# A change to a kernel

A Trainium2 kernel in raw Bass. Each change is traced through the code before it is run; then its result is given, and at the end why.

## The inputs

From the reference program:

~~~python
D_MODEL = 1024
BATCH = 1
SEQ = 512
DEPTH = 2
HEAD_DIM = 64
BLOCK = 128
A_HEADS = 8
A_KV = 2
WINDOW = 128
B_HEADS = 8
B_KV = 2
GRID_W = 64
C_WIDTH = 512
C_GROUPS = 4
C_GROUP_DIM = C_WIDTH // C_GROUPS
CHUNK = 128
N_BRANCH = 3
BRANCH_WIDTH = 512
ROPE_THETA = 10000.0
MEM_LEN = 256
X_HEADS = 4
X_HEAD_DIM = 128
X_WIDTH = X_HEADS * X_HEAD_DIM
D_FF = 2816
CONV_W = 3
ALPHA = (2 * DEPTH) ** 0.25
BETA = (8 * DEPTH) ** -0.25
LN_EPS = 1e-5
RMS_EPS = 1e-6
A_Q_W = A_HEADS * HEAD_DIM
A_KV_W = A_KV * HEAD_DIM
B_Q_W = B_HEADS * HEAD_DIM
B_KV_W = B_KV * HEAD_DIM
IN_SIZES = (A_Q_W, A_KV_W, A_KV_W, B_Q_W, B_KV_W, B_KV_W, 2 * C_WIDTH, N_BRANCH * D_MODEL)
D_IN = sum(IN_SIZES)
N_EVEN = (DEPTH + 1) // 2
N_ODD = DEPTH // 2
EPS = 1e-6
A_HEADS_2 = 4
A_WIDTH = D_MODEL // 2
HEAD_DIM_2 = A_WIDTH // A_HEADS_2
IDX_HEADS = 16
IDX_DIM = 64
TOPK_MAX = 256
Q_BLOCK = 128
ROPE_THETA_2 = 500000.0
POOL_WINDOWS = (2, 4, 8, 16)
B_WIDTH = D_MODEL - A_WIDTH
IN_AB = sum(AB_SIZES)
def setup_inputs(seed=0):
    out = dict(first_inputs(seed))
    for name, value in second_inputs(seed + 1).items():
        if name != "x":
            out[name + "_2"] = value
    return out
def setup_inputs(seed=0):
    import zlib
    import numpy as np
    out = dict(_drawn_inputs(seed))
    spreads = {}
    factors = {'b_gate': 3.674,
     'a_sink': 8.0,
     'b_q_gain': 8.0,
     'b_k_gain': 8.0,
     'c_ln_g': 7.98,
     'c_ln_b': 7.997,
     'c_bs': 8.0,
     'f_conv_b': 4.037,
     'norm_cross_2': 8.0,
     'norm_mem_2': 5.796,
     'a_q_norm_2': 8.0,
     'a_k_norm_2': 8.0,
     'conv_b_in_2': 5.536,
     'conv_dw_b_2': 3.269,
     'conv_ln_b_2': 6.31,
     'cross_q_norm_2': 8.0,
     'cross_k_norm_2': 8.0}
    for name, (base, spread) in spreads.items():
        noise = np.random.default_rng([zlib.crc32(name.encode()), seed]).standard_normal(out[name].shape)
        drawn = base * np.exp(spread * noise) if base else spread * noise
        out[name] = __import__('jax').numpy.asarray(drawn.astype(out[name].dtype))
    for name, factor in factors.items():
        out[name] = (out[name] * factor).astype(out[name].dtype)
    return out
~~~

## The kernel

This version passes the check below. Parts that the changes do not touch are left out, as marked.

~~~python
import numpy as np
import concourse.bass as bass
from concourse import mybir
from contextlib import ExitStack
F32 = mybir.dt.float32
F32R = mybir.dt.float32r
ALU = mybir.AluOpType
ACT = mybir.ActivationFunctionType
AX = mybir.AxisListType
S = 512
D = 1024
NT = 4
# ... lines 13 to 37 left out
MIXER2, CONVMOD = 6, 9
NRAW = 3
NR = 5
LOOK = 4
HEAD = 4
TAIL = 3
LEAD = 1
LEADT = 1
NU = 14480
PEC = (3, 4, 5, 6, 7)
SHIFTS = 9
SEMS = (
    "mm", "pe_at", "w_hi", "x_hi", "act_ev", "w_lo", "x_lo", "dve_ev", "pool_ev",
    "d_w0", "d_w1", "d_w2", "d_xt0", "d_xt1", "d_xt2", "d_xt3",
# ... lines 52 to 58 stand in the diff
class Events:
    def __init__(self, known, handles):
        self.known, self.handles = known, handles
        self.at, self.n = {}, dict.fromkeys(SEMS, 0)
    def up(self, sem, *names, by=1):
        self.n[sem] += by
        for name in names:
            assert name not in self.at, name
            self.at[name] = (sem, self.n[sem])
        return self.handles[sem], by
    def __getitem__(self, name):
# ... lines 70 to 78 left out
    def wait_ge(self, handle, value):
        if value and self.seen.get(str(handle), 0) < value:
            self.seen[str(handle)] = value
            if self.e is not DRY:
                self.e.wait_ge(handle, value)
# ... lines 84 to 107 left out
class Seven:
    def __init__(self, si, ph, pairs):
        self.si, self.ph, self.pairs = si, ph, tuple(pairs)
# ... lines 111 to 123 left out
def drive(*gens):
    live = [[g, r] for g, r in gens]
    while live:
        for item in list(live):
            for _ in range(item[1]):
                try:
                    next(item[0])
# ... lines 131 to 133 left out
def together(*gens):
    live = list(gens)
    while live:
        for g in list(live):
            try:
                next(g)
# ... lines 140 to 142 left out
def beside(main, *others):
    for _ in main:
        for g, r in others:
            for _ in range(r):
                next(g, None)
def chain(*fs):
    for f in fs:
        yield from f()
class Script:
    def __init__(self, plan):
# ... lines 153 to 162 left out
        self.raws = [j for j, d in enumerate(self.units) if d[0] != "seven"]
        self.raw = {j: r for r, j in enumerate(self.raws)}
    def add(self, *item):
        self.items.append(item)
    def take(self):
        b, before = self.free.pop(0)
# ... lines 169 to 173 left out
    def prefetch(self, i):
# ... lines 175 to 177 left out
        while self.split < min(i + 1 + LOOK, self.rel + NR, len(units)):
            if units[self.split][0] == "seven":
                _, F, q, c = units[self.split]
# ... lines 181 to 192 left out
    def gemm(self, G, evac, head=False, tail=None, fine=False):
        G.grp = [self.take() for _ in range(G.nout)]
        outs = list(range(G.nout))
        steps, q = [], min(HEAD, G.nu)
        if head:
            groups = [((0,), (0, 1)), ((1,), (2, 3))] if G.orient == "F" else [((t,), (t,)) for t in range(NT)]
            for n, (part, tiles) in enumerate(groups):
# ... lines 200 to 220 left out
        last = {s[0]: j for j, s in enumerate(steps)}
        for j, s in enumerate(steps):
# ... lines 223 to 228 left out
            if s[0] == "held":
                while self.held:
# ... lines 231 to 238 left out
            if ks[-1] == G.nk - 1 and part in (None, 1) and tail is None:
                for o in os_:
                    evac(o)
# ... lines 242 to 245 left out
    def ev(self, G):
        def evac(o):
            self.add("ev", G, o)
            self.give(G.grp[o])
        return evac
    def step_rest(self, n=1):
        for _ in range(n):
            if self.rest:
# ... lines 254 to 258 left out
                elif kind == "ln":
# ... lines 260 to 262 left out
    def rests(self):
        while self.rest:
# ... lines 265 to 268 left out
    def turn_upto(self, t):
        while any(kind == "turn" and tt <= t for kind, _, tt in self.rest):
# ... lines 271 to 282 left out
    def norm(self, si, t):
        if si <= 5:
            self.add("ln", si, t)
        if si >= 5:
            self.add("rms", si, t)
    def residual(self, si, name, idx, nk, op, norm=True, first=True, base=0):
        for hf in range(2):
            pieces = ((name, idx, hf * 512, hf * 512 + 512),)
            G = Gemm(si, "res", (hf, first, norm), nk, pieces, op, "T", 4, base=base)
            if not (norm and hf == 1):
                yield from self.gemm(G, self.ev(G))
                continue
            if si == 11:
                for t in range(NT):
                    self.add("store", 0, t)
                def last(t):
                    self.add("ev", G, t)
                    self.give(G.grp[t])
                    self.add("store", 1, t)
                yield from self.gemm(G, None, tail=last)
                continue
            self.last_res = G
            def tail(t):
# ... lines 306 to 310 left out
                else:
                    late = [("ln", si, 2), ("turn", si, 2), ("norm", si, 3)] if si in (2, 5) else \
                        [("ln", si, 2), ("norm", si, 3), ("turn", si, 2)]
                    self.rest = [("turn", si, 1)] + late + [("turn", si, 3)]
            yield from self.gemm(G, None, tail=tail)
# ... lines 316 to 335 left out
    def last_pairs(self, si, name, l):
# ... lines 337 to 351 left out
        def finish(t):
            if si == 11:
                for hf, G in enumerate(halves):
                    self.add("ev", G, t)
                    self.give(G.grp[t])
                    self.add("store", hf, t)
# ... lines 358 to 368 left out
        for t in range(2):
            part(t, 1)
            finish(t)
# ... lines 372 to 408 left out
    def attend(self, A, put, hold=False):
        n = len(A.items)
        grp, later, no = {}, [], 0
# ... lines 412 to 463 left out
    def mixer1(self, l):
# ... lines 465 to 483 left out
        def projB():
# ... lines 485 to 488 left out
            yield from self.gemm(G, self.ev(G), fine=True)
            G = Gemm(si, "v", l, 8, (("w_in", l, 2048, 2560),), "x", "T", 4)
            yield from self.gemm(G, self.ev(G), fine=True)
            while "sg" not in flag:
                yield
            for mgp in range(2):
                yield from gate(0, mgp)
            while "mg" not in flag:
                yield
            for mgp in range(2):
                yield from merge(0, mgp)
            for mgp in range(2):
                yield from gate(1, mgp)
        def last():
            for mgp in range(2):
                yield from merge(1, mgp, False)
            for mgp in range(2):
                yield from gate(2, mgp, False)
                for step, _ in enumerate(merge(2, mgp, False)):
# ... lines 508 to 516 left out
        def proA():
            for t in range(NT):
                self.add("rope", l, "A", t)
                yield
                turn("A", t)
        def proB():
            while "gotB" not in flag or "u" not in flag:
                yield
            for n in range(NT + 3):
                if 2 <= n <= NT + 1:
                    self.add("rope", l, "B", n - 2)
                if 1 <= n <= NT:
                    self.add("head_scale", l, n - 1)
                if n < NT:
                    self.add("head_norm", l, n)
# ... lines 532 to 536 left out
        def chunks():
            for t in range(NT):
                self.add("chunk_ln", l, t)
# ... lines 540 to 554 left out
        for _ in range(len(AA.items)):
            for steps in (first, normed, pb):
                next(steps, None)
        for _ in range(6):
            for steps in (first, second, pb):
                next(steps, None)
        flag.add("mg")
        for n, _ in enumerate(second):
            if n % 3 < 2:
                next(pb, None)
# ... lines 565 to 572 left out
    def cross1(self, l):
        si = 3 * l + CROSS
        self.add("gb_loads", si)
        G = Gemm(si, "xk", l, 8, (("x_wkv", l, 0, 512),), "mem", "F", 4, width=256)
        self.step_rest()
        for _ in self.gemm(G, self.ev(G)):
            self.step_rest()
        G = Gemm(si, "xv", l, 8, (("x_wkv", l, 512, 1024),), "mem", "T", 2)
        for _ in self.gemm(G, self.ev(G)):
# ... lines 582 to 587 left out
    def ffn(self, si, l):
# ... lines 589 to 591 left out
        up, down = ("f_w_up", "f_w_down") if one else (None, "ffn_w_down_2")
# ... lines 593 to 600 left out
        def made(pair, seven=None, per=(0, 0, 0, 0), loads={}):
            for step, _ in enumerate(ups(2 * pair)):
                if step in loads:
                    self.add("down_load", *loads[step], l)
# ... lines 605 to 609 left out
                for _ in range(per[step] if seven else 0):
                    next(seven, None)
# ... lines 612 to 614 left out
        F = [Seven(si, ph, range(3 * ph, 3 * ph + 3)) for ph in range(3)]
# ... lines 616 to 618 left out
        for ph in range(2):
            products, pair = self.seven(F[ph]), 3 * ph + 3
            made(pair, products, (0, 4, 4, 2))
            made(pair + 1, products, (2, 2, 0, 0), {n + 2: (F[ph + 1], F[ph], pair + n) for n in range(2)})
            made(pair + 2, loads={0: (F[ph + 1], F[ph], pair + 2)})
# ... lines 624 to 626 left out
        for _ in products:
            if self.soon:
                self.add(*self.soon.pop(0))
        while self.soon:
            self.add(*self.soon.pop(0))
        drive((self.last_pairs(si, down, l), 1))
    def mixer2(self):
# ... lines 634 to 637 left out
        def part(kind, tag, c0, c1, orient="T", nout=4, head=False, count=None):
# ... lines 639 to 641 left out
            def evac(o):
# ... lines 643 to 645 left out
            return self.gemm(G, evac, head=head)
        def queries(cg):
            for t in range(NT):
                while n_iq[cg] <= t:
# ... lines 650 to 659 left out
        def keys():
            while not n_ik[0]:
                yield
            for kind in ("ik_back", "ik_turn"):
# ... lines 664 to 666 left out
                for _ in range(3):
                    yield
        def scores(cg):
            while cg not in turned:
# ... lines 671 to 687 left out
        def choose():
            for group in ((1,), (2, 3)):
                while any(t not in scored for t in group):
# ... lines 691 to 698 left out
        def project():
            for which in range(2):
                yield from part("mq", which, which * 512, which * 512 + 512, count=n_q)
            yield from part("mu", 0, 1536, 2048, count=n_u)
            while 0 not in pro:
                yield
            yield from part("mv", 0, 1024, 1536)
        def turns():
            while len(scored) < NT:
                yield
            steps = [(which, t) for which in range(2) for t in range(NT)]
            for n in range(len(steps) + 4):
                if n < len(steps):
                    while n_q[steps[n][0]] < NT:
# ... lines 713 to 724 left out
        def pools():
            while n_u[0] < NT:
# ... lines 727 to 743 left out
        for _ in products:
            for steps, n in ((side, 3 if 0 in turned and len(scored) < NT else 2), (chooser, 7 if len(pro) == 2 else 3), (pool, 1)):
                for _ in range(n):
                    next(steps, None)
        beside(side, (chooser, 2))
        A = Att(("M", 0), si, 4, 128, 512, lambda t: (0, t + 1))
        def gated():
            steps = self.attend(A, self.put(A))
            for t, _ in A.items:
                while t not in picked:
                    yield
                yield next(steps)
            yield from steps
        drive((gated(), 1), (pool, 1), (chooser, 2))
        self.resid2(si, "w_out_ab_2", 0, "m2", True)
    def resid2(self, si, name, idx, op, mem):
        for n, _ in enumerate(self.residual(si, name, idx, 8, op)):
            if mem and n == 0:
                self.add("mem2_load", si + 1)
            if mem and n == 4:
                self.add("mem2_split", si + 1)
                self.add("mem2_low", si + 1)
    def convmod(self):
        si = CONVMOD
        gain = ("n_mix", 8)
        ready = set()
        def proj():
            for m in (0, 2, 4, 6):
# ... lines 772 to 775 left out
                def evac(o, m=m, ev=ev):
                    ev(o)
                    if o >= 2:
                        ready.add(m + o - 2)
                yield from self.gemm(G, evac, head=m == 0)
            self.last_cin = G
        def convs():
            for pair in ((0, 1), (2,)):
                while any(m not in ready for m in pair):
                    yield
                if 7 in ready:
# ... lines 787 to 789 left out
                for j in range(30):
                    self.add("conv", pair, j)
                    n += len(pair)
                    if n >= (4 if 7 not in ready else 6):
                        n = 0
                        yield
            self.add("conv_join", 2)
        def on_pe():
            while 0 not in ready:
                yield
            self.add("mem2_load", si + 1)
            self.add("tz_load", 0)
            yield
            yield
            self.add("mem2_split", si + 1)
# ... lines 805 to 832 stand in the diff
        self.add("conv_start")
        drive((proj(), 1), (convs(), 1), (on_pe(), 1))
        later = []
        self.add("c2_loads", 1)
        ahead = self.cross2_raw(1, 0, True, later)
        def fill(n):
            for _ in range(n):
                next(ahead, None)
        self.add("conv_mean", self.conv_g, 2, False, False)
        self.add("conv_mean", self.conv_g, 6, False, False)
        fill(2)
# ... lines 844 to 870 left out
        for evac in later:
            evac()
        self.resid2(si, "conv_w_out_2", 0, "conv", False)
    def cross2_raw(self, l, j, fine=False, later=None):
        si = 6 + 3 * l + CROSS
        name, op, n, gain = (("cross_wk_2", "mem", 2, "n_mem") if j < 2 else ("cross_wq_2", "x", 4, "n_cross"))
        G = Gemm(si, "craw", (l, j), 8, ((name, l, j % 2 * 512, j % 2 * 512 + 512),), op, "T", n, gain=(gain, l * 8))
        ev = self.ev(G)
        def evac(o):
            ev(o)
            self.got[l, j] = o + 1
        return self.gemm(G, evac if later is None else lambda o: later.append(lambda: evac(o)), fine=fine)
    def cross2(self, l):
        si = 6 + 3 * l + CROSS
        gm = ("n_mem", l * 8)
        if l == 0:
            self.add("c2_loads", l)
        def keys(j):
            for t in range(2):
                while self.got[l, j] <= t:
                    yield
                self.add("c_norm", l, j, t)
            for _ in range(3):
# ... lines 894 to 897 left out
        def queries(j):
            for t in range(NT):
                while self.got[l, j] <= t:
# ... lines 901 to 907 left out
        def values(cg):
            G = Gemm(si, "cval", (l, cg), 8, (("cross_wv_2", l, cg * 512, cg * 512 + 512),), "mem", "T", 2, gain=gm)
            return self.gemm(G, self.ev(G))
        def memory():
            if l == 0:
                yield from self.cross2_raw(l, 0)
            yield from self.cross2_raw(l, 1)
            yield from values(0)
        both = chain(lambda: keys(0), lambda: keys(1))
        beside(memory(), (both, 1), (self.rests(), 1))
        self.turn_upto(NT)
        drive((self.cross2_raw(l, 2), 1), (both, 1))
        drive((self.cross2_raw(l, 3), 1), (queries(2), 1))
        drive((values(1), 1), (queries(3), 1))
        A = Att(("C", l), si, 4, 256, 256, lambda t: (0, 2), group=2)
# ... lines 923 to 929 stand in the diff
        self.parked = nc.dram_tensor("park", (S, D), F32, kind="Internal").ap()
        self.hs = nc.dram_tensor("phase_in", (len(PEC), 128, S), F32, kind="Internal").ap()
        self.ys = nc.dram_tensor("phase_out", (len(PEC), 128, S), F32, kind="Internal").ap()
        sb = lambda n, s, d=F32: ctx.enter_context(nc.sbuf_tensor(n, s, d))
        self.x = sb("x", [128, NT, D])
        self.xh, self.xl = sb("xh", [128, 8, S], F32R), sb("xl", [128, 8, S], F32R)
        self.ah, self.al = sb("ah", [128, 12, S], F32R), sb("al", [128, 12, S], F32R)
        self.wr = sb("wr", [128, NRAW, 1024])
        self.wh, self.wl = sb("wh", [128, NR, 1024], F32R), sb("wl", [128, NR, 1024], F32R)
        self.gb = sb("gb", [128, 2, D])
        self.cst, self.par = sb("cst", [128, NCST]), sb("par", [128, NPAR])
# ... lines 941 to 997 left out
        self.hT = u(0, 3 * 542).rearrange("p (k s) -> p k s", k=3)
        self.hP = [u(1626 + 512 * q, 512) for q in range(len(PEC))]
        self.ph = [u(12016 + 544 * q, 544).rearrange("p (g t) -> p g t", g=4) for q in range(2)]
        self.halo = u(12016, 1088).rearrange("p (g t) -> p g t", g=8)[:, :, 0:8]
        self.yst = [u(13104 + 512 * q, 512) for q in range(2)]
# ... lines 1003 to 1047 left out
    def mraw(self, si):
        return self.mraws2[si == CONVMOD + 1]
# ... lines 1050 to 1078 left out
def rope_views(m, br, t):
# ... lines 1080 to 1083 left out
    src, dst = v(m.qk3[br][:, t, :]), v(m.ro[br][t % 2])
    tmp = [m.tmp[br][:, q * 320:(q + 1) * 320].rearrange("p (h g f) -> p h g f", h=10, g=g) for q in range(4)]
    cos, sin = bc(m.c("cos" + br)[:, t * 32:t * 32 + 32]), bc(m.c("sin" + br)[:, t * 32:t * 32 + 32])
    return src[:, :, :, 0, :], src[:, :, :, 1, :], dst[:, :, :, 0, :], dst[:, :, :, 1, :], tmp, cos, sin
def tensor_program(m, sc, ev, pe):
# ... lines 1089 to 1095 left out
    def mm(G, u, outs, part, fin):
# ... lines 1097 to 1102 left out
        for o in outs:
# ... lines 1104 to 1108 left out
            for kk, k in enumerate(G.ks(u)):
                xh, xl, kb = m.xh, m.xl, k
                if G.op == "x":
                    if G.si == 0:
                        pe.wait_ge(*ev["xt", k])
                    else:
                        for t in tiles:
                            pe.wait_ge(*ev["xs", G.si, t, k // 4 * 4])
                elif G.op == "mg":
                    pe.wait_ge(*ev["merged", G.si, k])
                elif G.op == "mem":
                    pe.wait_ge(*ev["mem", G.si])
# ... lines 1121 to 1151 left out
                for q, (lw, rw) in enumerate(seq):
# ... lines 1153 to 1160 left out
    def smm(F, q, c):
        j = F.slot[q, c]
        pe.wait_ge(*ev["w_lo", j])
        for tt in range(2):
# ... lines 1165 to 1168 left out
            if q in AFTER:
                pe.wait_ge(*ev["sev", F.si, F.ph, AFTER[q], tt])
            for kk, pair in enumerate(F.chunks[c]):
# ... lines 1172 to 1176 left out
                for n, (lw, rw) in enumerate(((hh, wh), (hh, wl), (hl, wh))):
                    i = pe.e.matmul(ps[:, :], lw, rw, start=g not in opened, stop=whole and n == 2, skip_group_check=True)
                    opened.add(g)
            names = [("grp7", F.si, F.ph, q, tt)] if whole else []
# ... lines 1181 to 1184 left out
    def turn_x(si, t, j, g):
        ps = begin(g)
        pe.wait_ge(*ev["d_cst"])
        src = m.slot(si, t) if si >= 6 else m.x[:, t, :]
        pe.wait_ge(*ev["xn" if si >= 6 else "ln", si, t])
        for q in range(4):
            i = pe.e.transpose(ps[:, tile(q)], src[:, tile(j + q)], ident)
        i.then_inc(*ev.up("pe_at", ("grp", g), ("turned", si, t, j)))
    def qk_turn(l, br, t, part, g):
        ps = begin(g)
        pe.wait_ge(*ev["d_cst"])
        src = m.kd[br][t % 2] if part else m.ro[br][t % 2]
# ... lines 1197 to 1202 left out
        for q in range(n):
            i = pe.e.transpose(ps[:, tile(q)], src[:, tile(q)], ident)
        i.then_inc(*ev.up("pe_at", ("grp", g), ("qk_turned", l, br, t, part)))
    def qk(A, i, g):
# ... lines 1207 to 1231 left out
        for q, (lw, rw) in enumerate(pairs):
            ins = pe.e.matmul(ps[:, 0:w], lw, rw, start=q == 0, stop=q == len(pairs) - 1)
        ins.then_inc(*ev.up("pe_at", ("grp", g)))
    def pt(A, i, g):
# ... lines 1236 to 1238 left out
        src = m.pbuf(A, i)
        n = src.shape[-1] // 128
        for q in range(n):
            ins = pe.e.transpose(ps[:, tile(q)], src[:, tile(q)], ident)
        ins.then_inc(*ev.up("pe_at", ("grp", g), ("p_turned", A.name, i)))
    def pv(A, i, g):
# ... lines 1245 to 1251 left out
        src = m.ptbuf(A, i)
# ... lines 1253 to 1268 left out
    def oput(A, t, c, no, g):
# ... lines 1270 to 1272 left out
        src = m.obuf(A, no)
# ... lines 1274 to 1276 left out
    def chunk(l, c, g):
        ps = begin(g)
        pe.wait_ge(*ev["d_ws", l])
        for n in range(NT):
            pe.wait_ge(*ev["chunk_ln", l, n])
# ... lines 1282 to 1318 left out
    def pool_sum(c, g):
        ps = begin(g)
        pe.wait_ge(*ev["d_band"])
        for t in range(NT):
            pe.wait_ge(*ev["mu", t])
            src = m.mut[:, t, tile(c)]
# ... lines 1325 to 1336 left out
    def conv_pe(ch, q, g, bank):
        if g == 0:
            begin(bank)
            pe.wait_ge(*ev["phase_in", ch])
# ... lines 1341 to 1345 left out
        i.then_inc(*ev.up("pe_at", ("tz_used", n), *([("grp", bank), ("phase_used", q)] if g == 3 else [])))
    def conv_mean(g, ch, start, stop):
# ... lines 1348 to 1350 left out
        pe.wait_ge(*ev["conv_y", ch])
# ... lines 1352 to 1356 left out
        for ch in range(8):
# ... lines 1358 to 1379 left out
    does = dict(mm=mm, smm=smm, turn_x=turn_x, qk_turn=qk_turn, qk=qk, pt=pt, pv=pv, oput=oput, chunk=chunk, iq_turn=iq_turn,
# ... lines 1381 to 1385 left out
def scalar_program(m, sc, ev, act):
# ... lines 1387 to 1395 left out
    def split_seven(j):
        _, F, q, c = sc.units[j]
# ... lines 1398 to 1439 left out
    def rms(si, t):
        ss, rs = m.st[:, 240 + t:241 + t], m.st[:, 244 + t:245 + t]
        if si == 5:
            act.wait_ge(*ev["ln", si, t])
# ... lines 1444 to 1465 left out
    def mem2_split(si):
# ... lines 1467 to 1473 left out
    def head_norm(l, t):
# ... lines 1475 to 1526 left out
    def evac(G, o):
# ... lines 1528 to 1596 left out
        elif G.kind == "cin" and o < 2:
# ... lines 1598 to 1600 left out
            if m0 >= 4:
                act.wait_ge(*ev["hT", m0 - 4 + o])
            act.e.activation(m.th[(m0 + o) % 4], ps[:, :], ACT.Tanh, bias=m.hbc[:, m0 + o:m0 + o + 1], scale=0.5) \
                .then_inc(*ev.up("act_ev", done, ("th", m0 + o)))
        elif G.kind == "craw":
# ... lines 1606 to 1613 left out
            src = ps[:, :] if on_act or j < 2 else m.craw(l, j)[:, o, :]
# ... lines 1615 to 1666 left out
    def conv_pe_ev(ch, q, bank):
        ps = psum(bank)
        if q >= 2:
            act.wait_ge(*ev["d_ys", q - 2])
# ... lines 1671 to 1673 left out
        i.then_inc(*ev.up("act_ev", ("free", bank), ("conv_ps", ch)))
    def conv_var(g):
        for ch in range(8):
# ... lines 1677 to 1692 left out
    does = dict(xt=xt, split=split, hid_hi=hid_hi, turn_x=turn_x, rms=rms, merged=merged, mem_load=mem_load, mem2_split=mem2_split,
                head_norm=head_norm, qk_turn=qk_turn, qk=qk, pt=pt, on=on, oput=oput, chunk=chunk, ev=evac,
# ... lines 1695 to 1699 left out
def vector_program(m, sc, ev, dve):
# ... lines 1701 to 1714 left out
    def split_seven(j):
        _, F, q, c = sc.units[j]
# ... lines 1717 to 1757 left out
    def sev(F, q, tt):
        ps = bk[sc.bank[F.home[HOME[q]][tt]]]
        dve.wait_ge(*ev["grp7", F.si, F.ph, q, tt])
# ... lines 1761 to 1763 left out
        for n, (half, hf) in enumerate(PART[q]):
            t = 2 * half + tt
            xs = m.x[:, t, hf * 512:hf * 512 + 512]
# ... lines 1767 to 1791 left out
    def turn_x(si, t, j, g):
        ps = bk[sc.bank[g]]
        dve.wait_ge(*ev["xs_hi", si, t, j])
        dve.e.tensor_tensor(m.xl[:, j:j + 4, tile(t)], four(ps), m.xh[:, j:j + 4, tile(t)].bitcast(F32), ALU.subtract) \
            .then_inc(*ev.up("x_lo", ("free", g), ("xs", si + 1, t, j)))
    def ln(si, t):
# ... lines 1798 to 1809 left out
        dve.e.scalar_tensor_tensor(x, x, rs, m.gb[:, 1, :], ALU.mult, ALU.add) \
            .then_inc(*ev.up("dve_ev", ("ln", si, t)))
# ... lines 1812 to 1815 left out
    def mem_split(si):
        dve.wait_ge(*ev["mem_hi", si])
        dve.e.tensor_tensor(m.meml, m.mraw(si).rearrange("p (k s) -> p k s", k=8), m.memh.bitcast(F32), ALU.subtract) \
            .then_inc(*ev.up("x_lo", ("mem", si)))
# ... lines 1820 to 1822 left out
    def head_norm(l, t):
# ... lines 1824 to 1826 left out
    def head_scale(l, t):
# ... lines 1828 to 1831 left out
    def rope(l, br, t):
        x1, x2, d1, _, tmp, cos, sin = rope_views(m, br, t)
# ... lines 1834 to 1926 left out
    def chunk_ln(l, t):
# ... lines 1928 to 1939 left out
        dve.e.scalar_tensor_tensor(x, x, rs, m.lb, ALU.mult, ALU.add).then_inc(*ev.up("dve_ev", ("chunk_ln", l, t)))
# ... lines 1941 to 1954 left out
    def evac(G, o):
        g = G.grp[o]
        done = ("free", g)
        if G.kind == "res":
            hf, first, norm = G.tag
            xs = m.x[:, o, hf * 512:hf * 512 + 512]
# ... lines 1961 to 1968 left out
            else:
                dve.e.tensor_tensor(xs, xs, ps[:, :], ALU.add).then_inc(*ev.up("dve_ev", done, name))
            if G.si < 6 and norm and hf == 0:
                own()
                dve.e.bn_stats(m.st[:, o * 16:o * 16 + 6], xs).then_inc(*ev.up("dve_ev"))
# ... lines 1974 to 2026 left out
        elif G.kind == "cin":
# ... lines 2028 to 2032 left out
            else:
                ps = psum(g)
                dve.wait_ge(*ev["th_half", f])
                if f < 3:
                    i = dve.e.scalar_tensor_tensor(m.hT[:, f, 30:542], ps[:, :], m.p("cv_bin", f, 1), th, ALU.add, ALU.mult)
                else:
                    i = dve.e.scalar_tensor_tensor(m.in_time(m.hP[f - 3]), m.by_four(ps[:, :]), m.p("cv_bin", f, 1),
                                                   m.by_four(th), ALU.add, ALU.mult)
                i.then_inc(*ev.up("dve_ev", done, ("hT", f)))
# ... lines 2042 to 2063 left out
    def rope_in_place(src, nh, half, cs, t, scratch, *names):
        cos = m.c("cos" + cs)[:, t * half:t * half + half].unsqueeze(1).broadcast_to([128, nh, half])
        sin = m.c("sin" + cs)[:, t * half:t * half + half].unsqueeze(1).broadcast_to([128, nh, half])
        v, n = heads(src, nh), nh * half
# ... lines 2068 to 2141 left out
    def conv_start():
# ... lines 2143 to 2145 left out
        dve.e.memset(m.hT[:, :, 0:30], 0.0).then_inc(*ev.up("dve_ev", "conv_zero"))
    def conv0(pair):
        dve.wait_ge(*ev["conv_zero"])
        for ch in pair:
            dve.wait_ge(*ev["hT", ch])
            dve.e.tensor_scalar(m.cacc[ch], m.hT[:, ch, 30:542], m.p("dw_w", ch * 31 + 30, 1), m.p("dw_b", ch, 1),
                                ALU.mult, ALU.add).then_inc(*ev.up("dve_ev", ("conv_at", ch, 0)))
        if len(pair) == 1:
            dve.e.tensor_scalar(m.ysum, m.hT[:, ch, 0:512], m.p("dw_w", ch * 31, 1), None, ALU.mult) \
                .then_inc(*ev.up("dve_ev", ("conv_at", ch, 1)))
    def conv(pair, j):
        if len(pair) == 1 and j == 0:
            return
        for ch in pair:
# ... lines 2160 to 2162 left out
            names = [at, ("conv_y", ch)] if j == 29 and len(pair) == 2 else [at]
            taps, w = m.hT[:, ch, j:j + 512], m.p("dw_w", ch * 31 + j, 1)
# ... lines 2165 to 2169 left out
    def conv_join(ch):
        own()
        dve.e.tensor_tensor(m.in_time(m.y[:, ch, :]), m.by_four(m.cacc[ch]), m.by_four(m.ysum), ALU.add) \
            .then_inc(*ev.up("dve_ev", ("conv_y", ch)))
# ... lines 2174 to 2178 left out
        for ch in range(8):
# ... lines 2180 to 2210 left out
    does = dict(xt=xt, split=split, comb=comb, hid_lo=hid_lo, combo=combo, sev=sev, turn_x=turn_x, ln=ln, merged=merged, mem_load=mem_split, mem2_low=mem_split,
                gate_bias=gate_bias, head_norm=head_norm, head_scale=head_scale, rope=rope, qk_turn=qk_turn, qk=qk, pt=pt, on=on, oput=oput,
                chunk_ln=chunk_ln, chunk=chunk, ev=evac, iq_rope=iq_rope, iq_turn=iq_turn, ik_back=ik_back,
# ... lines 2214 to 2217 left out
    for kind, *args in sc.items:
        if kind in does:
            does[kind](*args)
def gpsimd_program(m, sc, ev, pool):
# ... lines 2222 to 2230 left out
    def ln(si, t):
# ... lines 2232 to 2234 left out
    def rms(si, t):
        pool.wait_ge(*ev["ss", si, t])
        rstd(m.st[:, 244 + t:245 + t], m.st[:, 240 + t:241 + t], 1.0 / D, RMS_EPS, ("rs", si, t))
    def head_norm(l, t):
# ... lines 2239 to 2241 left out
    def head_scale(l, t):
# ... lines 2243 to 2250 left out
    def rope(l, br, t):
        x1, x2, _, d2, tmp, cos, sin = rope_views(m, br, t)
# ... lines 2253 to 2271 left out
    def chunk_ln(l, t):
# ... lines 2273 to 2275 left out
    def evac(G, o):
# ... lines 2277 to 2285 left out
        ch = mgp * 4 + o
# ... lines 2287 to 2290 left out
    def mem2_split(si):
        if si == CONVMOD + 1:
            return
        for t in range(2):
            pool.wait_ge(*ev["mss", si, t])
        rstd(m.mrs, m.mrs, 1.0 / D, RMS_EPS, ("mrs", si))
    def mq_norm(which, t):
        ss = m.mrow(which, t)
        pool.wait_ge(*ev["mq_sq", which, t])
        rstd(ss, ss, 1.0 / 128, RMS_EPS, ("mq_rs", which, t))
    def mq_scale(which, t):
        v = heads(m.mraws[which][:, t, :], 4)
        pool.wait_ge(*ev["mq_scaled", which, t])
# ... lines 2304 to 2314 stand in the diff
            does[kind](*args)
def sync_program(m, sc, ev, sp):
    ins = m.ins
    def weights(r):
        if r < len(sc.raws):
            _, nk, pieces, _ = sc.units[sc.raws[r]]
            n = nk * sum(p[3] - p[2] for p in pieces)
            sp.e.dma_start(m.wr[:, r % NRAW, 0:n], ins["wpk"][r, :, 0:n]) \
                .then_inc(*ev.up(f"d_w{r % NRAW}", ("d_w", sc.raws[r]), by=16))
    def down_load(F, before, pair, l):
        n = F.pairs.index(pair)
# ... lines 2326 to 2329 left out
        sp.e.dma_start(m.wd[:, n].rearrange("p b c -> p (b c)"), ins["wdn"][(F.si // 6 * 2 + l) * 9 + pair, :, :]) \
            .then_inc(*ev.up(f"d_sw{n}", ("d_sw", F.si, pair), by=16))
    def start():
        for q in range(8):
            sp.e.dma_start(m.u(q * 512, 512), ins["xT"][:, q * 512:q * 512 + 512]) \
                .then_inc(*ev.up(f"d_xt{q}", ("d_xt", q), by=16))
            if q < NRAW:
                weights(q)
        sp.e.dma_start(m.cst[:, :], ins["cst"]).then_inc(*ev.up("d_cst", "d_cst", by=16))
        sp.e.dma_start(m.par[:, :], ins["par"]).then_inc(*ev.up("d_par", "d_par", by=16))
# ... lines 2340 to 2345 left out
    def mix_loads(l):
        if l:
            sp.wait_ge(*ev["merge", l - 1, 2, 1, 3])
        sp.e.dma_start(m.gq, row("b_q_gain", l, 64)).then_inc(*ev.up("d_gain0", ("d_gain", ("B", l), 0), by=16))
        sp.e.dma_start(m.gk, row("b_k_gain", l, 64)).then_inc(*ev.up("d_gain1", ("d_gain", ("B", l), 1), by=16))
        sp.e.dma_start(m.sink, row("a_sink", l, 8)).then_inc(*ev.up("d_sink", ("d_sink", l), by=16))
    def park(l):
        if l:
            for t in range(NT):
                sp.wait_ge(*ev["ln", 3 * l - 1, t])
                sp.e.dma_start(m.parked[tile(t), :], m.x[:, t, :]).then_inc(*ev.up(f"d_park{t}", ("d_park", l, t), by=16))
    def gb_rows(si):
        l, n = si // 3, si % 3 + 1
        sp.e.dma_start(m.gb[:, 0, :], row(f"ln{n}_g", l, D)).then_inc(*ev.up("d_gb0", ("d_gb", si, 0), by=16))
        sp.e.dma_start(m.gb[:, 1, :], row(f"ln{n}_b", l, D)).then_inc(*ev.up("d_gb1", ("d_gb", si, 1), by=16))
    def chunk_loads(l):
        sp.wait_ge(*ev["qk_turned", l, "B", 3, 1])
        sp.wait_ge(*ev["o_turned", ("B", l), 3])
        sp.e.dma_start(m.lg, row("c_ln_g", l, 512)).then_inc(*ev.up("d_lg", ("d_lg", l), by=16))
        sp.e.dma_start(m.lb, row("c_ln_b", l, 512)).then_inc(*ev.up("d_lb", ("d_lb", l), by=16))
        sp.e.dma_start(m.bs, row("c_bs", l, 512)).then_inc(*ev.up("d_bs", ("d_bs", l), by=16))
        sp.e.dma_start(m.wsT, ins["wsT"][l, :, :]).then_inc(*ev.up("d_ws", ("d_ws", l), by=16))
        sp.wait_ge(*ev["pv", ("B", l), 31])
        gb_rows(3 * l)
    def gb_loads(si):
        sp.wait_ge(*ev["ln", si - 1, 3])
        gb_rows(si)
    def mem_load(si):
        sp.wait_ge(*ev["merge", si // 3, 2, 1, 3])
        sp.e.dma_start(m.mraw(si), ins["memT"]).then_inc(*ev.up("d_mem", ("d_mem", si), by=16))
    def back(l):
        sp.wait_ge(*ev["merged", 3 * l, 7])
        src = m.parked if l else ins["x"]
        for t in range(NT):
            if l:
                sp.wait_ge(*ev["d_park", l, t])
            sp.e.dma_start(m.x[:, t, :], src[tile(t), :]).then_inc(*ev.up(f"d_back{t}", ("d_back", l, t), by=16))
    def m2_loads():
        sp.wait_ge(*ev["xs", 6, 3, 4])
        sp.e.dma_start(m.mgain[0], row("a_q_norm_2", 0, 128)).then_inc(*ev.up("d_gain0", ("d_gain", ("M", 0), 0), by=16))
        sp.e.dma_start(m.mgain[1], row("a_k_norm_2", 0, 128)).then_inc(*ev.up("d_gain1", ("d_gain", ("M", 0), 1), by=16))
    def pool_loads():
        sp.wait_ge(*ev["causal", 3])
        sp.e.dma_start(m.pband, ins["pband"]).then_inc(*ev.up("d_band", "d_band", by=16))
        sp.e.dma_start(m.pw_, ins["pool_w_2"]).then_inc(*ev.up("d_pw", "d_pw", by=16))
    def mem2_load(si):
        if si == MIXER2 + 1:
            sp.wait_ge(*ev["pv", ("M", 0), 15])
        else:
            sp.wait_ge(*ev["xs", CONVMOD, 3, 4])
        sp.e.dma_start(m.mraw(si), ins["mem_2T"]).then_inc(*ev.up("d_mem", ("d_mem", si), by=16))
# ... lines 2397 to 2428 stand in the diff
        else:
            sp.wait_ge(*ev["mem", CONVMOD + 1])
            sp.wait_ge(*ev["d_ys", 4])
        sp.e.dma_start(m.cgain[0], row("cross_q_norm_2", l, 256)).then_inc(*ev.up("d_gain0", ("d_gain", ("C", l), 0), by=16))
        sp.e.dma_start(m.cgain[1], row("cross_k_norm_2", l, 256)).then_inc(*ev.up("d_gain1", ("d_gain", ("C", l), 1), by=16))
    def store(hf, t):
        a = slice(hf * 512, hf * 512 + 512)
        sp.wait_ge(*ev["res", 11, hf, t])
        sp.e.dma_start(m.out[tile(t), a], m.x[:, t, a]).then_inc(*ev.up(f"d_out{hf * 4 + t}", ("d_out", hf, t), by=16))
    def finish():
        for t in range(NT):
            sp.wait_ge(*ev["d_park", 1, t])
            for hf in range(2):
                sp.wait_ge(*ev["d_out", hf, t])
# ... lines 2443 to 2449 stand in the diff
def emit(nc, ins, out, sc):
    with ExitStack() as ctx:
        m = Mem(nc, ctx, ins, out)
        programs = [tensor_program, vector_program, scalar_program, gpsimd_program, sync_program]
        ev = Events(None, dict.fromkeys(SEMS))
        for f in programs:
            f(m, sc, ev, Engine(DRY))
        ev = Events(ev.at, {name: ctx.enter_context(nc.semaphore(name)) for name in SEMS})
        block = ctx.enter_context(nc.Block())
        @block.tensor
        def _(eng):
            tensor_program(m, sc, ev, Engine(eng))
        @block.vector
        def _(eng):
            vector_program(m, sc, ev, Engine(eng))
        @block.scalar
        def _(eng):
            scalar_program(m, sc, ev, Engine(eng))
        @block.gpsimd
        def _(eng):
            gpsimd_program(m, sc, ev, Engine(eng))
        @block.sync
        def _(eng):
# ... lines 2473 to 2499 left out
def bands():
    b = np.zeros((128, 4, 272), np.float32)
    j, t = np.arange(128)[:, None], np.arange(128)[None, :]
    for c, w in enumerate(POOL_W):
# ... lines 2504 to 2511 left out
def lay_out(inputs, plan):
# ... lines 2513 to 2520 left out
    a["memT"] = feature_major(g["mem"][0])
# ... lines 2522 to 2557 left out
    for j, (k0, nk, pieces, _) in enumerate(plan):
# ... lines 2559 to 2577 left out
def kernel(**inputs):
    import concourse.bacc as _bacc
    from concourse import mybir as _mybir
    from concourse.bass_utils import run_bass_kernel_spmd as _run
# ... lines 2582 to 2584 left out
    ins = {k: nc.dram_tensor("in_" + k, v.shape, _mybir.dt.float32, kind="ExternalInput").ap()
# ... lines 2586 to 2590 left out
~~~

## The check

Each version is built for the chip and then run in the instruction-level simulator with its race detector on. The run must end, and the outputs must be finite and agree with the reference within bounds. A version can fail by a data race, a semaphore race, a deadlock, NaN or inf, wrong values, a read of memory that it has not written, or a refusal by the build. The simulator fills memory that was never written with NaN and refuses most reads of bytes that still belong to an earlier tile.

## Change 1, to the kernel above

~~~diff
--- before.py
+++ after.py
@@ -52,7 +52,8 @@
     "d_xt4", "d_xt5", "d_xt6", "d_xt7", "d_par", "d_cst", "d_gain0", "d_gain1", "d_sink",
     "d_gb0", "d_gb1", "d_lg", "d_lb", "d_bs", "d_ws", "d_mem", "d_row0", "d_row1", "d_pw", "d_band",
     "d_back0", "d_back1", "d_back2", "d_back3", "d_park0", "d_park1", "d_park2", "d_park3",
-    "d_hs", "d_ph0", "d_ph1", "d_ys", "d_yb", "d_tz0", "d_tz1", "d_tz2", "d_tz3",
+    "d_hs0", "d_hs1", "d_hs2", "d_hs3", "d_hs4", "d_ph0", "d_ph1", "d_ys",
+    "d_yb0", "d_yb1", "d_yb2", "d_yb3", "d_yb4", "d_tz0", "d_tz1", "d_tz2", "d_tz3",
     "d_sw0", "d_sw1", "d_sw2",
     "d_out0", "d_out1", "d_out2", "d_out3", "d_out4", "d_out5", "d_out6", "d_out7",
 )
@@ -805,28 +806,42 @@
             self.add("mem2_low", si + 1)
             yield
             self.add("tz_load", 1)
-            for q, m in enumerate(PEC):
-                while m not in ready:
-                    yield
-                self.add("phase_put", m, q)
-                yield
-                if q < 2:
-                    self.add("phase_get", m, q)
-            self.add("tz_load", 2)
-            self.add("tz_load", 3)
-            for q, m in enumerate(PEC):
+            def block(q, m):
                 bank = self.take()
                 for g in range(4):
+                    n = 4 * q + g
                     self.add("conv_pe", m, q, g, bank)
-                    if 0 < 4 * q + g < 4 * len(PEC) - 3:
-                        self.add("tz_load", 4 * q + g + 3)
-                    if g % 2:
+                    later = n + 2 if n < 2 else n + 3
+                    if n != 2 and later < 4 * len(PEC):
+                        self.add("tz_load", later)
+                    if q == 0 or g % 2:
                         yield
                 self.add("conv_pe_ev", m, q, bank)
                 self.give(bank)
                 if q + 2 < len(PEC):
                     self.add("phase_get", PEC[q + 2], q + 2)
                 self.add("phase_out", m, q)
+            while 3 not in ready:
+                yield
+            self.add("phase_put", 3, 0)
+            self.add("phase_get", 3, 0)
+            for _ in range(4):
+                yield
+            early = block(0, 3)
+            for q, m in enumerate(PEC):
+                while m not in ready:
+                    next(early, None)
+                    yield
+                if q:
+                    self.add("phase_put", m, q)
+                if q == 1:
+                    self.add("phase_get", m, q)
+            yield from early
+            self.add("tz_load", 4)
+            self.add("tz_load", 5)
+            for q, m in enumerate(PEC):
+                if q:
+                    yield from block(q, m)
             self.conv_g = self.take()
             for n, ch in enumerate((0, 1, 3, 4, 5)):
                 self.add("conv_mean", self.conv_g, ch, n == 0, False)
@@ -923,7 +938,7 @@
         drive((self.attend(A, self.put(A), True), 1))
         self.resid2(si, "cross_wo_2", l, "att2", False)
 def tz_at(n):
-    return 1 + (n - 1) % 3 if n else 0
+    return n % 2 if n < 4 else (2, 3, 1)[(n - 4) % 3]
 class Mem:
     def __init__(self, nc, ctx, ins, out):
         self.ins, self.out = ins, out
@@ -2304,11 +2319,34 @@
         pool.wait_ge(*ev["d_gain", ("M", 0), which])
         pool.e.tensor_tensor(v, v, m.mgain[which].unsqueeze(1).broadcast_to([128, 4, 128]), ALU.mult) \
             .then_inc(*ev.up("pool_ev", ("mq_gain", which, t)))
+    def phase_put(ch, q):
+        pool.wait_ge(*ev["hT", ch])
+        pool.e.dma_start(m.hs[q, :, :], m.hP[q]).then_inc(*ev.up(f"d_hs{q}", ("d_hs", q), by=16))
+    def phase_get(ch, q):
+        pool.wait_ge(*ev["d_hs", q])
+        pool.wait_ge(*ev["conv_zero"])
+        if q >= 2:
+            pool.wait_ge(*ev["phase_used", q - 2])
+        src = m.hs[q, :, :].rearrange("(g c) (p t) -> p c g t", g=4, p=4)
+        for p in range(4):
+            pool.e.dma_start(m.ph[q % 2][32 * p:32 * p + 32, :, 8:136], src[p]) \
+                .then_inc(*ev.up(f"d_ph{q % 2}", *([("phase_in", ch)] if p == 3 else []), by=16))
+    def phase_out(ch, q):
+        pool.wait_ge(*ev["conv_ps", ch])
+        pool.e.dma_start(m.ys[q, :, :], m.yst[q % 2]).then_inc(*ev.up("d_ys", ("d_ys", q), by=16))
+        pool.wait_ge(*ev["d_ys", q])
+        if ch in (6, 7):
+            pool.wait_ge(*ev["conv_y", ch - 6])
+        src = m.ys[q, :, :].rearrange("(p c) (g t) -> g c p t", g=4, p=4)
+        for g in range(4):
+            pool.e.dma_start(m.y[32 * g:32 * g + 32, ch, :].rearrange("c (p t) -> c p t", p=4), src[g]) \
+                .then_inc(*ev.up(f"d_yb{q}", *([("conv_y", ch)] if g == 3 else []), by=16))
     def conv_col(g):
         pool.wait_ge(*ev["conv_cols"])
         pool.e.tensor_tensor(m.ctot[:, 0:4], m.ctot[:, 0:4], m.c("pw")[:, 0:4], ALU.pow) \
             .then_inc(*ev.up("pool_ev", "conv_root"))
-    does = dict(ln=ln, rms=rms, head_norm=head_norm, head_scale=head_scale, rope=rope, chunk_ln=chunk_ln, ev=evac, mem2_split=mem2_split,
+    does = dict(phase_put=phase_put, phase_get=phase_get, phase_out=phase_out,
+                ln=ln, rms=rms, head_norm=head_norm, head_scale=head_scale, rope=rope, chunk_ln=chunk_ln, ev=evac, mem2_split=mem2_split,
                 mq_norm=mq_norm, mq_scale=mq_scale, conv_col=conv_col)
     for kind, *args in sc.items:
         if kind in does:
@@ -2397,32 +2435,10 @@
         for t in range(2 if si == MIXER2 + 1 else 0):
             sp.e.dma_start(m.mrows[t], ins["mem_2"][tile(t), :]).then_inc(*ev.up(f"d_row{t}", ("d_row", si, t), by=16))
     def tz_load(n):
-        sp.wait_ge(*ev[("xs", CONVMOD, 3, 4) if n == 0 else ("mem", CONVMOD + 1) if n == 1 else ("hT", 7) if n < 4 else
-                       ("tz_used", n - 3)])
+        sp.wait_ge(*ev[("xs", CONVMOD, 3, 4) if n == 0 else ("mem", CONVMOD + 1) if n == 1 else ("tz_used", n - 2) if n < 4 else
+                       ("hT", 7) if n < 6 else ("tz_used", n - 3)])
         b = tz_at(n)
         sp.e.dma_start(m.tz[b], ins["tz"][n, :, :]).then_inc(*ev.up(f"d_tz{b}", ("d_tz", n), by=16))
-    def phase_put(ch, q):
-        sp.wait_ge(*ev["hT", ch])
-        sp.e.dma_start(m.hs[q, :, :], m.hP[q]).then_inc(*ev.up("d_hs", ("d_hs", q), by=16))
-    def phase_get(ch, q):
-        sp.wait_ge(*ev["d_hs", q])
-        sp.wait_ge(*ev["conv_zero"])
-        if q >= 2:
-            sp.wait_ge(*ev["phase_used", q - 2])
-        src = m.hs[q, :, :].rearrange("(g c) (p t) -> p c g t", g=4, p=4)
-        for p in range(4):
-            sp.e.dma_start(m.ph[q % 2][32 * p:32 * p + 32, :, 8:136], src[p]) \
-                .then_inc(*ev.up(f"d_ph{q % 2}", *([("phase_in", ch)] if p == 3 else []), by=16))
-    def phase_out(ch, q):
-        sp.wait_ge(*ev["conv_ps", ch])
-        sp.e.dma_start(m.ys[q, :, :], m.yst[q % 2]).then_inc(*ev.up("d_ys", ("d_ys", q), by=16))
-        sp.wait_ge(*ev["d_ys", q])
-        if ch in (6, 7):
-            sp.wait_ge(*ev["conv_y", ch - 6])
-        src = m.ys[q, :, :].rearrange("(p c) (g t) -> g c p t", g=4, p=4)
-        for g in range(4):
-            sp.e.dma_start(m.y[32 * g:32 * g + 32, ch, :].rearrange("c (p t) -> c p t", p=4), src[g]) \
-                .then_inc(*ev.up("d_yb", *([("conv_y", ch)] if g == 3 else []), by=16))
     def c2_loads(l):
         if l == 0:
             sp.wait_ge(*ev["o_turned", ("M", 0), 3])
@@ -2443,7 +2459,7 @@
         sp.e.nop()
     does = dict(start=start, split=split, mix_loads=mix_loads, park=park, chunk_loads=chunk_loads, gb_loads=gb_loads,
                 mem_load=mem_load, back=back, m2_loads=m2_loads, pool_loads=pool_loads, mem2_load=mem2_load,
-                c2_loads=c2_loads, tz_load=tz_load, phase_put=phase_put, phase_get=phase_get, phase_out=phase_out, store=store, down_load=down_load, finish=finish)
+                c2_loads=c2_loads, tz_load=tz_load, store=store, down_load=down_load, finish=finish)
     for kind, *args in sc.items:
         if kind in does:
             does[kind](*args)
~~~

### Trace

1. The diff in order.
 - `SEMS`: `d_hs` becomes `d_hs0..4` and `d_yb` becomes `d_yb0..4`.
 - `on_pe`: the phase work becomes a generator `block(q, m)`. Block 0 is created early and interleaved with the projection. The `tz_load` order changes.
 - `tz_at`: slot order becomes 0,1,0,1,2,3,1,2,3,1,…
 - Pool gains `phase_put`, `phase_get` and `phase_out`, with per-q semaphores. They touch `hP`, `hs`, `ph`, `yst`, `ys` and `y`.
 - Sync loses those three, and the waits in `tz_load` change.

2. Semaphore names. `ev.up(f"d_hs{q}", ("d_hs", q), by=16)` gives each put its own counter, and the get waits 16 on it. `d_yb{q}` takes four DMAs, with `("conv_y", ch)` at the fourth, so the value is 64 and only the full count passes. `d_ph{q % 2}` also takes four per block: q=0 ends at 64, q=2 at 128. Can q=2's increments satisfy q=0's wait? Its get waits `phase_used` 0, which PE raises after having waited `phase_in` 3. `d_ys` is waited for before the next increment on the same queue. The Trainium skill's page on DMA warns against two in-flight transfers sharing a semaphore with a wait on a partial count. Here every wait asks for the total of everything issued so far on that semaphore. Closed. The semaphore count grows by 8 from about 60, below the 256 on the core, of which some are reserved.

3. The slots of `tz`. n=0→0, 1→1, 2→0, 3→1, 4→2, 5→3, 6→1, 7→2, 8→3, 9→1, 19→(15%3=0)→2.
 - n=2 overwrites the slot of 0 and waits `("tz_used", 0)`.
 - n=3 overwrites that of 1 and waits 1.
 - n=4 and 5 are the first uses of slots 2 and 3 and wait `("hT", 7)`. The old code put n=2 and 3 in these slots under the same wait.
 - n=6 reuses slot 1, last held by 3, and waits `tz_used` 3.
 - n=7 waits 4, which held slot 2; n=19 waits 16, also slot 2.
 Slot 1's first use still waits `("mem", CONVMOD + 1)`. Every wait names the previous owner. PE's use of the slot is in 1341-1345, left out.

4. Are all 20 loads issued once, and in counter order? Block 0: n=0 adds load 2, n=1 adds 3, n=2 adds none (`n != 2`), n=3 adds 6. Then `tz_load` 4 and 5. Then n=4 adds 7, …, n=16 adds 19, and n=17 would give 20, which the bound excludes. Loads 2..19 each occur once. Program order per slot is 0,2; 1,3,6,9,…; 4,7,…; 5,8,…. Load 6 precedes 4 and 5 in the sync queue and waits `tz_used` 3, an earlier script item on PE, whose own load 3 is earlier in the sync queue. No cycle.

5. Does a stalled sync queue starve PE of weights? `tz_load` 2 waits on conv_pe 0. That PE item precedes it in the script, and so do the weight loads for the matmuls before conv_pe 0, which were issued by earlier split items. Its other inputs are `phase_in` 3 (Pool, earlier) and load 0 (earlier). Waits point backwards in script order, so this costs time only.

6. The dangerous place is the tail of block 0, which adds `("phase_get", 5, 2)`. Pool's get waits `("d_hs", 2)`, raised only by `("phase_put", 5, 2)` on the same Pool queue. If block 0's tail were scripted before that put, Pool would wait for itself for ever. So rounds must be counted.

7. Rounds. A `cin` gemm has 4 outputs of 128 columns, 512 columns per k; a unit holds 1024, so two k per unit and four units for 8 k. With one step per unit (the step builder is partly left out), a gemm takes four rounds. Channels 2 and 3 become ready together at the end of the m=2 gemm, in round R, since `ready.add(m + o - 2)` runs for o=2 and 3. In R `on_pe`, last in the `drive`, adds put 0 and get 0 and yields; four yields bring it to R+4. There the m=4 gemm has run its fourth step, so 4 and 5 are ready. Put 1, get 1 and put (5,2) are added before block 0 starts at all.

8. With slower gemms: the tail needs the fifth `next(early)`, as q=0 yields four times. `next(early)` while channel 4 is missing happens from R+4 on, so the tail would come at R+8. The gemm would need nine or more rounds to lose. Four units without `fine` do not reach that. If the step count is as worked out, put 2 comes first. The remaining gets: (6,3) is added by block 1 and (7,4) by block 2, both after all puts. Closed on that count.

9. Continue to channels 6 and 7. Four `next(early)` calls fall in R+4..R+7, and at R+8 6 and 7 are ready: puts 3 and 4 are added, then the tail (conv_pe_ev, get 2, phase_out(3,0)). `phase_put(7,4)` makes Pool wait `hT` 7, so the write of `y[:, 3]` is still after `hT` 7, as it was transitively before through load 2. If `y` shares bytes with the tanh buffers, this order still holds. The addresses of `y` and `th` are left out.

10. Early writes. `ph` (12016..13104) and `yst` (13104..14128) do not meet `hT` (0..1626) or `hP` (1626..4186). Gets wait `conv_zero`, so the halo memset is ordered. conv_pe_ev may now write `yst` before `hT` 7, which the old load 2 prevented; which other views cover that range is left out. `yst[q % 2]` reuse waits `d_ys` q-2 on Scalar. `ph` slot reuse waits `phase_used`.

11. PSUM. Block 0 takes one bank while a projection gemm holds four. Eight exist, and the gemm gives back its four at evacuation. conv_pe's bank stays taken across other matmuls, but those are in other banks, and the Trainium skill's PSUM page confines a first matmul's clearing to its own bank. Closed.

12. Pool as issuer. It reads and writes SBUF and DRAM only, fp32 to fp32, no transpose, partition in dim 0 on both SBUF sides: legal. DMA order on the queue is not assumed: get waits `d_hs`, the read of `ys` waits `d_ys`. For 6 and 7 the wait on `conv_y` 0/1 moved along. Sync's `c2_loads` still waits `d_ys` 4 by semaphore, not by queue order. No other printed line names `d_hs` or `d_yb` as a semaphore.

13. Descriptor space. x 16, xh+xl 32, ah+al 48, wr 12, wh+wl 40, gb 8 and, if NU sizes its own tensor, 56.6 KiB make 212.6 KiB before `cst` and `par`. The Trainium skill's SBUF page gives 224 active and about 208 usable after the descriptor carveout. So the construction, in 2582-2584, left out, probably trims that scratch, and Pool now issues software-generated DMAs. How the builder treats a trimmed scratch cannot be read here; it remains a risk of a refusal or a ring fault, not a finding.

14. Pool's queue order. phase_out blocks Pool until conv_ps and d_ys. Later Pool work in this stage, such as `conv_col`, is scripted afterwards. DVE's convolutions for `conv_y` 0 and 1 need nothing from later Pool items. No cycle.

15. Weighing. No certain fault appears. The riskiest access is get (5,2), closed by the four bare yields that place put (5,2) before block 0. Next come the unseen scratch size and the unseen overlays of `yst`. Slots, counters and waits all agree, so the forecast is a pass.

Verdict before the run: it passes the check (chance of passing: 75 in 100).

### Result

The version passed the check. It also gave the right result on a Trainium2 chip.

## Why change 1 passed

A near version failed with a semaphore race:

~~~text
SemaphoreRace: Pool (I-30129) waits for semaphore $144 d_hs >= 48, which can be met by Pool (I-30123) (incremented it to 48) and also by Pool (I-30127) (incremented it to 80): on hardware the wait may pass after either.
~~~

From that version to this one:

~~~diff
--- before.py
+++ after.py
@@ -53,5 +53,6 @@
     "d_gb0", "d_gb1", "d_lg", "d_lb", "d_bs", "d_ws", "d_mem", "d_row0", "d_row1", "d_pw", "d_band",
     "d_back0", "d_back1", "d_back2", "d_back3", "d_park0", "d_park1", "d_park2", "d_park3",
-    "d_hs", "d_ph0", "d_ph1", "d_ys", "d_yb", "d_tz0", "d_tz1", "d_tz2", "d_tz3",
+    "d_hs0", "d_hs1", "d_hs2", "d_hs3", "d_hs4", "d_ph0", "d_ph1", "d_ys",
+    "d_yb0", "d_yb1", "d_yb2", "d_yb3", "d_yb4", "d_tz0", "d_tz1", "d_tz2", "d_tz3",
     "d_sw0", "d_sw1", "d_sw2",
     "d_out0", "d_out1", "d_out2", "d_out3", "d_out4", "d_out5", "d_out6", "d_out7",
@@ -2321,5 +2322,5 @@
     def phase_put(ch, q):
         pool.wait_ge(*ev["hT", ch])
-        pool.e.dma_start(m.hs[q, :, :], m.hP[q]).then_inc(*ev.up("d_hs", ("d_hs", q), by=16))
+        pool.e.dma_start(m.hs[q, :, :], m.hP[q]).then_inc(*ev.up(f"d_hs{q}", ("d_hs", q), by=16))
     def phase_get(ch, q):
         pool.wait_ge(*ev["d_hs", q])
@@ -2340,5 +2341,5 @@
         for g in range(4):
             pool.e.dma_start(m.y[32 * g:32 * g + 32, ch, :].rearrange("c (p t) -> c p t", p=4), src[g]) \
-                .then_inc(*ev.up("d_yb", *([("conv_y", ch)] if g == 3 else []), by=16))
+                .then_inc(*ev.up(f"d_yb{q}", *([("conv_y", ch)] if g == 3 else []), by=16))
     def conv_col(g):
         pool.wait_ge(*ev["conv_cols"])
~~~

The easiest place to break was the completion count of the `phase_put` DMAs. Five of them are issued from Pool, and several can be in flight when a `phase_get` waits. The line that keeps this right is `.then_inc(*ev.up(f"d_hs{q}", ("d_hs", q), by=16))`: each put has its own counter, so `pool.wait_ge(*ev["d_hs", q])` asks for 16 on a semaphore that no other DMA raises.

The near version put all five on `"d_hs"`. There the wait for q=2 asks for 48. In the script all five puts can precede that get, and the message shows it: one Pool increment brings `d_hs` to 48, a later one to 80, and the wait can be met by either. On that version put 2's data need not have landed when the get reads `m.hs[2]`.

The rule is in the message and in the Trainium skill's DMA page: DMAs in flight on one semaphore can fill each other's count, so one semaphore per in-flight slot.

The `d_yb` split gives each block's four `y` writes a counter of their own. The message does not name `d_yb`.

The trace in hindsight. Step 2 decided it: each put has "its own counter, and the get waits 16 on it". Step 9's order, puts 3 and 4 before get 2, agrees with the message's 48 and 80, though step 2 did not tie the split to that order.

Step 2 is too broad in "every wait asks for the total of everything issued so far on that semaphore": Scalar's `act.wait_ge(*ev["d_ys", q - 2])` can come after Pool has issued the `ys` write of q-1 on `d_ys`. That wait is still safe, because Pool waits for `d_ys` q-2 before it issues q-1, as step 2 also says.

Steps 6 to 8 rest on the gemm's step count, partly left out; the pass settles that no self-wait occurred. Step 9 left open whether `y` shares bytes with the tanh buffers, step 10 what shares bytes with `yst`, and step 13 the descriptor scratch; the passing simulator run and the right result on the chip settle these for this version.

To carry over. When DMAs of a series are moved or reordered so that several can be in flight before the first wait, check that each wait's count cannot be filled by a later DMA on the same semaphore; one semaphore per in-flight transfer closes it.
